# A change to a kernel

A Trainium2 kernel in Tile. Each change is traced through the code before it is run; then its result is given, and at the end why.

## The inputs

From the reference program:

~~~python
D_MODEL = 1024
BATCH = 1
SEQ = 4096
DEPTH = 1
MIX_WIDTH = D_MODEL
GLA_HEADS = 4
GLA_WIDTH = MIX_WIDTH // 2
GLA_DV = GLA_WIDTH // GLA_HEADS
GLA_DK = GLA_DV // 2
GLA_QK = GLA_HEADS * GLA_DK
GLA_GATE_RANK = 16
GLA_GATE_NORM = 16.0
GDN_HEADS = 4
GDN_WIDTH = MIX_WIDTH - GLA_WIDTH
GDN_DK = GDN_WIDTH // GDN_HEADS
GDN_DV = GDN_DK
CONV_WIDTH = 4
CHUNK = 64
LN_EPS = 1e-5
RMS_EPS = 1e-6
ALPHA = (2.0 * DEPTH) ** 0.25
BETA_INIT = (8.0 * DEPTH) ** -0.25
IN_SIZES = (
    GLA_QK,
    GLA_QK,
    GLA_WIDTH,
    GLA_GATE_RANK,
    GLA_WIDTH,
    3 * GDN_WIDTH,
    GDN_HEADS,
    GDN_HEADS,
    GDN_WIDTH,
)
IN_COLS = sum(IN_SIZES)
kernel_name = 'hymba_gla_gdn_deepnorm_adaln'
_first_inputs = setup_inputs
_narrow_inputs = setup_inputs
~~~

The reference program's inputs, by name, type and shape:

~~~text
x: float32 [1, 4096, 1024]
c: float32 [1, 1024]
w_ada: float32 [1, 1024, 3072]
b_ada: float32 [1, 3072]
w_in: float32 [1, 1024, 3608]
gla_w_gate_up: float32 [1, 16, 256]
gla_b_gate: float32 [1, 256]
gla_norm_w: float32 [1, 128]
gdn_conv_w: float32 [1, 4, 1536]
gdn_a_log: float32 [1, 4]
gdn_dt_bias: float32 [1, 4]
gdn_norm_w: float32 [1, 128]
w_out: float32 [1, 1024, 1024]
ln_w: float32 [1, 1024]
ln_b: float32 [1, 1024]
~~~

## The kernel

This version passes the check below. Parts that the changes do not touch are left out, as marked.

~~~python
import math
from contextlib import ExitStack
import numpy as np
import concourse.bass as bass
import concourse.bacc as _bacc
import concourse.tile as _tile
from concourse import mybir
from concourse.masks import make_identity
from concourse._compat import with_exitstack
from concourse.bass_utils import run_bass_kernel_spmd as _run
F32 = mybir.dt.float32
F32R = mybir.dt.float32r
AF = mybir.ActivationFunctionType
ALU = mybir.AluOpType
PSUM = bass.MemoryType.PSUM
DRAM = bass.MemoryType.DRAM
P = 128
D = 1024
KT = D // P
TB = 512
ALPHA = 2.0 ** 0.25
RMS_EPS = 1e-6
LN_EPS = 1e-5
@with_exitstack
def tile_hybrid(ctx, tc, xp, x, c, wada, bada, w_gla, w_vl, w_gdn, w_out, wup, bgate,
                gla_nw, convw, a_log, dt_bias, gdn_nw, ln_w, ln_b, out):
    nc = tc.nc
    T = out.shape[0]
    NB = T // TB
    NCH = T // P
    mul, add, sub = ALU.mult, ALU.add, ALU.subtract
    ysp = nc.dram_tensor("y_spill", (NB, 4, P, 2, TB), F32).ap()
    hsp = nc.dram_tensor("h_spill", (NB, KT, P, 2, TB), F32).ap()
    dsp = nc.dram_tensor("d_spill", (2, NB, 8 * P), F32).ap()
    wsp = nc.dram_tensor("w_spill", (2, 4, P, 2, D), F32).ap()
    lrsp = nc.dram_tensor("lr_spill", (NB, 80, TB), F32).ap()
    usp = nc.dram_tensor("u_spill", (2, NB, 4, 8, 32, 32), F32).ap()
    rsp = nc.dram_tensor("r_spill", (2, NB, 4, 8, 32, 32), F32).ap()
    const = ctx.enter_context(tc.tile_pool(name="const", bufs=1))
    wpool = ctx.enter_context(tc.tile_pool(name="wpool", bufs=8))
    lnp = ctx.enter_context(tc.tile_pool(name="lnp", bufs=2))
    hpool = ctx.enter_context(tc.tile_pool(name="hpool", bufs=9))
    xpool = ctx.enter_context(tc.tile_pool(name="xpool", bufs=3))
    banks = {}
    def share_banks(ph, n):
        banks["proj"] = ph.enter_context(tc.tile_pool(name="pproj", bufs=n, space=PSUM))
        banks["work"] = ph.enter_context(tc.tile_pool(name="pwork", bufs=8 - n, space=PSUM))
    def proj_psum():
        return banks["proj"].tile([P, TB], F32, name="pp", tag="pp")
    def work_psum():
        return banks["work"].tile([P, TB], F32, name="pw", tag="pw")
    def tt(out, a, b, op):
        nc.vector.tensor_tensor(out=out, in0=a, in1=b, op=op)
    def stt(out, a, s, b, op0, op1):
        nc.vector.scalar_tensor_tensor(out=out, in0=a, scalar=s, in1=b, op0=op0, op1=op1)
    last_table = [None]
    def keep_after(ins, other, reason):
        tc.add_manual_dep(ins.ins, other.ins.name,
                          mybir.DependencyInfo(mybir.DependencyClass.NoSync, mybir.DependencyReason.DATA),
                          reason=reason)
    def in_order(ins):
        if last_table[0] is not None:
            keep_after(ins, last_table[0], "table order")
        last_table[0] = ins
    last_mm, side_after = [None], [None]
    def pe(ins):
        if side_after[0] is not None:
            keep_after(ins, side_after[0], "woven order")
        else:
            last_mm[0] = ins
    def mm(out, lhsT, rhs, start, stop):
        pe(nc.tensor.matmul(out, lhsT=lhsT, rhs=rhs, start=start, stop=stop))
    def transpose(out, in_, identity):
        pe(nc.tensor.transpose(out, in_=in_, identity=identity))
    def act(out, in_, func, **kw):
        ins = nc.scalar.activation(out=out, in_=in_, func=func, **kw)
        if func in (AF.Exp, AF.Ln, AF.Silu):
            in_order(ins)
    def load_table():
        in_order(nc.scalar.preload_act_table_set("natural_log_exp_and_others"))
    def load_silu():
        in_order(nc.scalar.preload_act_table_set("silu_and_others"))
    def copy_a(out, in_):
        nc.scalar.copy(out=out, in_=in_)
    ident = const.tile([P, P], F32, name="ident")
    make_identity(nc, ident)
    onecol = const.tile([P, 1], F32, name="onecol")
    nc.gpsimd.memset(onecol, 1.0)
    zerocol = const.tile([P, 1], F32, name="zerocol")
    nc.gpsimd.memset(zerocol, 0.0)
    lnepscol = const.tile([P, 1], F32, name="lnepscol")
    nc.gpsimd.memset(lnepscol, LN_EPS)
    half, minus_half = (const.tile([P, 8], F32, name=n) for n in ("half", "minus_half"))
    nc.gpsimd.memset(half, 0.5)
    nc.gpsimd.memset(minus_half, -0.5)
    grow = const.tile([P, D], F32, name="grow")
    def load_const(ap, shape, name):
        t = const.tile(shape, F32, name=name)
        nc.sync.dma_start(out=t, in_=ap)
        return t
    bada_sb = load_const(bada, [P, 24], "bada_sb")
    modc = const.tile([P, 24], F32, name="modc")
    def mod_col(cb, wt, j, k):
        t = 8 * j + k
        mc = modc[:, t:t + 1]
        nc.vector.scalar_tensor_tensor(out=wt, in0=wt, scalar=1.0, in1=cb, op0=mul, op1=mul, accum_out=mc)
        stt(mc, mc, 0.0 if j == 0 else 1.0, bada_sb[:, t:t + 1], add, add)
    def load_small():
        return (load_const(bgate, [P, 2], "bgate_sb"),
                load_const(gla_nw, [P, 1], "gnw"), load_const(gdn_nw, [P, 1], "dnw"),
                load_const(convw, [P, 12, 4], "convw_sb"),
                load_const(a_log.to_broadcast([P, 4]), [P, 4], "alog_sb"),
                load_const(dt_bias.to_broadcast([P, 4]), [P, 4], "dtb_sb"))
    def prep_w(src, scale=None):
        raw = xpool.tile([P, 1024], F32, name="raw", tag="x")
        nc.sync.dma_start(out=raw, in_=src)
        w = wpool.tile([P, 2, 1024], F32R, name="w", tag="w")
        if scale is None:
            copy_a(w[:, 0], raw)
            tt(w[:, 1], raw, w[:, 0].bitcast(F32), sub)
        else:
            act(w[:, 0], raw, AF.Copy, scale=scale)
            stt(w[:, 1], raw, scale, w[:, 0].bitcast(F32), mul, sub)
        return w
    def raw_out(i):
        raw = xpool.tile([P, 1024], F32, name="wo_raw", tag="x")
        nc.sync.dma_start(out=raw, in_=w_out[i // 4, i % 4])
        return raw
    def keep_out(i, raw):
        raw3 = raw.rearrange("p (k n) -> p k n", k=2)
        tt(raw3, raw3, grow[:, (i // 4) * TB:(i // 4) * TB + TB].unsqueeze(1).to_broadcast([P, 2, TB]), mul)
        hi = xpool.tile([P, 1024], F32R, name="wo_hi", tag="x")
        copy_a(hi, raw)
        lo = xpool.tile([P, 1024], F32R, name="wo_lo", tag="x")
        tt(lo, raw, hi.bitcast(F32), sub)
        nc.sync.dma_start(out=wsp[i // 4, i % 4][:, 0], in_=hi.bitcast(F32))
        nc.sync.dma_start(out=wsp[i // 4, i % 4][:, 1], in_=lo.bitcast(F32))
    def load_out(hf, i):
        w = wpool.tile([P, 2, 1024], F32R, name="w", tag="w")
        nc.sync.dma_start(out=w.bitcast(F32), in_=wsp[hf, i])
        return w
    def pair(pool):
        return pool.tile([P, 2, TB], F32R, name="h", tag="h")
    def halves(pool):
        def room(k):
            t = pair(pool)
            return t[:, 0], t[:, 1]
        return room
    def split(src, room):
        hi, lo = room
        copy_a(hi, src)
        tt(lo, src, hi.bitcast(F32), sub)
        return hi, lo
    def mod_split(xt, k):
        j = k % 2
        nc.vector.tensor_scalar(out=xt[:, j], in0=xt[:, j], scalar1=modc[:, 8 + k:9 + k],
                                scalar2=modc[:, k:k + 1], op0=mul, op1=add)
        t = pair(hpool)
        return split(xt[:, j], (t[:, 0], t[:, 1])), t
    def keep_h(b, tiles):
        for k, t in enumerate(tiles):
            nc.sync.dma_start(out=hsp[b, k], in_=t.bitcast(F32))
    def make_h(b):
        h, tiles = [], []
        for kk in range(4):
            xt = xpool.tile([P, 2, TB], F32, name="xt", tag="x")
            nc.sync.dma_start(out=xt, in_=xp[b, kk])
            for j in range(2):
                parts, t = mod_split(xt, 2 * kk + j)
                h.append(parts)
                tiles.append(t)
        keep_h(b, tiles)
        return h
    def load_h(b):
        h = []
        for k in range(KT):
            t = pair(hpool)
            nc.sync.dma_start(out=t.bitcast(F32), in_=hsp[b, k])
            h.append((t[:, 0], t[:, 1]))
        return h
    def mm3(ps, lhs, rhs, first, last):
        mm(ps, lhsT=lhs[0], rhs=rhs[0], start=first, stop=False)
        mm(ps, lhsT=lhs[0], rhs=rhs[1], start=False, stop=False)
        mm(ps, lhsT=lhs[1], rhs=rhs[0], start=False, stop=last)
    def proj_k(ps, w, h, k):
        cs = slice(k * P, (k + 1) * P)
        mm3(ps, (w[:, 0, cs], w[:, 1, cs]), h[k], k == 0, k == KT - 1)
    def weave(side, main):
        busy = True
        last_mm[0] = None
        while True:
            side_after[0] = last_mm[0] if busy else None
            n = next(side, None)
            side_after[0] = None
            if n is None:
                break
            for _ in range(n):
                busy = busy and next(main, main) is not main
        for _ in main:
            pass
    def power(pool, x, e, name):
        y = pool.tile([P, 8], F32, name=name, tag=name)
        nc.gpsimd.tensor_tensor(out=y, in0=x, in1=e, op=ALU.pow)
        return y
    abt = const.tile([P, NCH, 8], F32, name="abt")
    NC2 = 2 * NCH
    def gtile(name, dt=F32):
        return const.tile([P, 2, NC2], dt, name=name)
    beta, dmid, dneg, ed, edl, een = (gtile(n) for n in ("beta", "dmid", "dneg", "ed", "edl", "een"))
    def gate_scalars():
        tmp4 = xpool.tile([P, 8, P], F32, name="tmp4", tag="x")
        mle = tmp4[:, 0]
        nc.gpsimd.memset(mle, 1.0)
        nc.gpsimd.affine_select(out=mle, in_=mle, compare_op=ALU.is_ge, fill=0.0, base=0,
                                pattern=[[1, P]], channel_multiplier=-1)
        def v4(x):
            return x.rearrange("p q (n h) -> p n q h", h=2)
        def tmp(i):
            return tmp4[:, i, 0:2 * NC2].rearrange("p (q n) -> p q n", q=2)
        a_ = tmp(1)
        dtb4 = dtb_sb.rearrange("p (q h) -> p q h", q=2)
        ab_a = abt[:, :, 0:4].rearrange("p n (q h) -> p n q h", q=2)
        ab_b = abt[:, :, 4:8].rearrange("p n (q h) -> p n q h", q=2)
        tt(v4(a_), ab_a, dtb4.unsqueeze(1).to_broadcast([P, NCH, 2, 2]), add)
        sp = tmp(2)
        load_table()
        act(sp, a_, AF.Abs)
        act(sp, sp, AF.Exp, scale=-1.0)
        act(sp, sp, AF.Ln, bias=onecol)
        stt(sp.rearrange("p q n -> p (q n)"), a_.rearrange("p q n -> p (q n)"), 0.0,
            sp.rearrange("p q n -> p (q n)"), ALU.max, add)
        nega = tmp4[:, 4, 0:4]
        act(nega, alog_sb, AF.Exp)
        nc.vector.tensor_scalar_mul(out=nega, in0=nega, scalar1=-1.0)
        g_ = tmp(3)
        tt(v4(g_), v4(sp), nega.rearrange("p (q h) -> p q h", q=2).unsqueeze(1).to_broadcast([P, NCH, 2, 2]), mul)
        nc.vector.tensor_copy(out=v4(beta), in_=ab_b)
        act(beta, beta, AF.Exp, scale=-1.0)
        nc.vector.tensor_scalar_add(out=beta, in0=beta, scalar1=1.0)
        nc.vector.reciprocal(out=beta, in_=beta)
        gf = g_.rearrange("p q n -> p (q n)")
        pd = work_psum()
        mm(pd[:, 0:2 * NC2], lhsT=mle, rhs=gf, start=True, stop=True)
        act(ed.rearrange("p q n -> p (q n)"), pd[:, 0:2 * NC2], AF.Exp)
        pl = work_psum()
        mm(pl[:, 0:2 * NC2], lhsT=onecol.to_broadcast([P, P]), rhs=gf, start=True, stop=True)
        act(edl.rearrange("p q n -> p (q n)"), pl[:, 0:2 * NC2], AF.Exp)
        mgt = tmp4[:, 6]
        nc.vector.tensor_scalar(out=mgt, in0=mle, scalar1=-1.0, scalar2=1.0, op0=mul, op1=add)
        pn = work_psum()
        mm(pn[:, 0:2 * NC2], lhsT=mgt, rhs=gf, start=True, stop=True)
        act(een.rearrange("p q n -> p (q n)"), pn[:, 0:2 * NC2], AF.Exp)
        nc.vector.tensor_scalar_add(out=mle[0:P // 2], in0=mle[0:P // 2], scalar1=-1.0)
        pm = work_psum()
        mm(pm[:, 0:2 * NC2], lhsT=mle, rhs=gf, start=True, stop=True)
        nc.vector.tensor_copy(out=dmid.rearrange("p q n -> p (q n)"), in_=pm[:, 0:2 * NC2])
        nc.vector.tensor_scalar_mul(out=dneg, in0=dmid, scalar1=-1.0)
        pt = work_psum()
        transpose(pt[:, 0:P], in_=dmid.rearrange("p q n -> p (q n)"), identity=ident)
        rows = tmp4[:, 5]
        copy_a(rows, pt[:, 0:P])
        nc.sync.dma_start(out=dsp.rearrange("t b (n c) -> (t b n) c", c=P), in_=rows)
    with ExitStack() as ph:
        share_banks(ph, 3)
        gp = ph.enter_context(tc.tile_pool(name="gla", bufs=1))
        gp2 = ph.enter_context(tc.tile_pool(name="gla2", bufs=2))
        cb = gp.tile([P, D], F32, name="cb")
        nc.sync.dma_start(out=cb, in_=c.to_broadcast([P, D]))
        m64 = gp.tile([P, 64], F32, name="m64")
        nc.gpsimd.memset(m64, 1.0)
# ... lines 271 to 274 left out
        rmask = gp.tile([P, TB], F32, name="rmask")
        nc.gpsimd.memset(rmask, 1.0)
        nc.gpsimd.memset(rmask.rearrange("p (n c) -> p n c", c=64)[:, :, 0:1], 0.0)
        wvl = gp.tile([P, 2, KT, 280], F32R, name="wvl")
        def prep_wvl(i):
            raw = gp.tile([P, D], F32, name="raw", tag="o")[:, 0:560].rearrange("p (k n) -> p k n", k=2)
            nc.sync.dma_start(out=raw, in_=w_vl[:, 2 * i:2 * i + 2])
            copy_a(wvl[:, 0, 2 * i:2 * i + 2], raw)
            nc.gpsimd.tensor_tensor(out=wvl[:, 1, 2 * i:2 * i + 2], in0=raw,
                                    in1=wvl[:, 0, 2 * i:2 * i + 2].bitcast(F32), op=sub)
        w80 = gp.tile([80, 256], F32R, name="w80")
        lrt = gp.tile([P, 4, 80], F32R, name="lrt")
        nc.gpsimd.memset(lrt.bitcast(F32), 0.0)
        def prep_up():
            raw = xpool.tile([P, D], F32, name="raw", tag="x")[0:80, 0:256]
            nc.gpsimd.memset(raw, 0.0)
            for r in range(3):
                nc.sync.dma_start(out=raw[32 * r:32 * r + 16], in_=wup)
            nc.vector.tensor_copy(out=w80, in_=raw)
            tt(w80[32:64], raw[32:64], w80[32:64].bitcast(F32), sub)
        def v_out(t, b, VS, g, ps):
            copy_a(VS[0:64, g, 0, :], ps[0:64, 0:256])
            copy_a(VS[64:128, g, 1, :], ps[64:128, 0:256])
            if t == 0:
                lr2 = lrt[:, g, 0:64].rearrange("p (r c) -> p r c", r=2)[:, :, 0:16]
                nc.vector.tensor_copy(out=lr2, in_=ps[:, 256:272].unsqueeze(1).to_broadcast([P, 2, 16]))
                tt(lrt[:, g, 64:80], ps[:, 256:272], lrt[:, g, 0:16].bitcast(F32), sub)
                nc.vector.tensor_copy(out=abt[:, 4 * b + g, :], in_=ps[:, 272:280])
        def lr_rows(t, b):
            lr = gp.tile([80, TB], F32R, name="lr", tag="lr")
            if t == 0:
                pt = work_psum()
                for g in range(4):
                    transpose(pt[0:80, g * P:(g + 1) * P], in_=lrt[:, g].bitcast(F32), identity=ident)
                copy_a(lr, pt[0:80])
            else:
                raw = gp.tile([P, TB], F32, name="lr_raw", tag="la")[0:80]
                nc.sync.dma_start(out=raw, in_=lrsp[b])
                copy_a(lr, raw)
            return lr
        def decays(t, lr):
            z = work_psum()
            mm(z, lhsT=w80[:, t * P:(t + 1) * P], rhs=lr, start=True, stop=True)
            la = gp.tile([P, TB], F32, name="la", tag="la")
            act(la, z, AF.Abs, bias=bgate_sb[:, t:t + 1])
            mz = gp.tile([P, TB], F32, name="mz", tag="mz")
            nc.vector.tensor_scalar(out=mz, in0=z, scalar1=bgate_sb[:, t:t + 1], scalar2=0.0,
                                    op0=add, op1=ALU.min)
            load_table()
            act(la, la, AF.Exp, scale=-1.0)
            act(la, la, AF.Ln, bias=onecol)
            tt(mz, mz, la, sub)
            bc = gp.tile([P, TB], F32, name="bc", tag="bc")
            nc.vector.tensor_tensor_scan(out=bc, data0=rmask, data1=mz, initial=0.0, op0=mul, op1=add)
            bc3 = bc.rearrange("p (n c) -> p n c", c=64)
            e2 = gp.tile([P, 8, 64], F32, name="e2", tag="e2")
            tt(e2, bc3, bc3[:, :, 31:32].to_broadcast([P, 8, 64]), sub)
            e1 = gp.tile([P, 8, 64], F32, name="e1", tag="la")
            act(e1, e2, AF.Exp, scale=1.0 / 16)
            e3 = gp.tile([P, 4, 2, 64], F32, name="e3", tag="e3")
            act(e3.rearrange("p g r c -> p (g r c)"), bc, AF.Exp, scale=1.0 / 16)
            act(e2, e2, AF.Exp, scale=-1.0 / 16)
            e4 = gp.tile([P, 8, 64], F32, name="e4", tag="e4")
            tt(e4, bc3[:, :, 63:64].to_broadcast([P, 8, 64]), bc3, sub)
            act(e4, e4, AF.Exp, scale=1.0 / 16)
            return e1, e2, e3, e4
        def from_q(qp, W, e1, e3):
# ... lines 342 to 356 left out
        def scale_k(kp, e2, e4):
            tt(e2, kp.rearrange("p (n c) -> p n c", c=64), e2, mul)
            tt(e4, kp.rearrange("p (n c) -> p n c", c=64), e4, mul)
            return e2, e4
        def from_k(kt_, kh, qt, W):
# ... lines 362 to 368 left out
            khf = kh.rearrange("p n c -> p (n c)")
            pt = work_psum()
            for g in range(4):
                transpose(pt[:, g * P:(g + 1) * P], in_=khf[:, g * P:(g + 1) * P], identity=ident)
            pt4 = pt.rearrange("p (g h c) -> p g h c", g=4, h=2)
            copy_a(W[0:64, :, 0, :, 0:64], pt4[0:64])
            copy_a(W[64:128, :, 1, :, 64:128], pt4[64:128])
            mb = m64.unsqueeze(1).to_broadcast([P, 4, 64])
            for hh in range(2):
                tt(W[0:64, :, 0, hh, 64:128], pas[hh][0:64, 0:4], mb[0:64], mul)
                tt(W[64:128, :, 1, hh, 0:64], pas[hh][64:128, 0:4], mb[64:128], mul)
        def values(t, b, wv, h, VS):
            nw = 256 if t else 280
            vps = [proj_psum() for _ in range(2)]
            for k in range(KT):
                for j in range(2):
                    values_k(vps[j][:, 0:nw], wv, h, k, j)
                yield
            for j in range(2):
                v_out(t, b, VS, j, vps[j])
            for g in range(2, 4):
                ps = proj_psum()
                for k in range(KT):
                    values_k(ps[:, 0:nw], wv, h, k, g)
                    if k % 2:
                        yield
                v_out(t, b, VS, g, ps)
        def values_k(ps, wv, h, k, g):
            ts_ = slice(g * P, (g + 1) * P)
            mm3(ps, (h[k][0][:, ts_], h[k][1][:, ts_]), (wv(0, k), wv(1, k)), k == 0, k == KT - 1)
        def chunks(W, VS, VS_next, o, ss):
            for n in range(8):
                g, r = n // 2, n % 2
                pm = work_psum()
                for hh in range(2):
                    mm(pm[:, hh * P:(hh + 1) * P], lhsT=W[:, g, r, hh, :],
                                     rhs=VS[:, g, r, hh * P:(hh + 1) * P], start=True, stop=True)
                if r == 0:
                    nc.vector.tensor_copy(out=VS[0:64, g, 1, :], in_=pm[0:64, 0:256])
                    copy_a(o[64:128, g, :], pm[64:128, 0:256])
                else:
                    if g < 3:
                        nc.vector.tensor_copy(out=VS[64:128, g + 1, 0, :], in_=pm[64:128, 0:256])
                    elif VS_next is not None:
                        nc.vector.tensor_copy(out=VS_next[64:128, 0, 0, :], in_=pm[64:128, 0:256])
                    copy_a(o[0:64, g, :], pm[0:64, 0:256])
                    sq = gp2.tile([P, 2, P], F32, name="sq", tag="sq")
                    o2 = o[:, g].rearrange("p (h v) -> p h v", h=2)
                    nc.gpsimd.tensor_tensor(out=sq, in0=o2, in1=o2, op=mul)
                    nc.vector.tensor_reduce(out=ss[:, 2 * g:2 * g + 2], in_=sq, op=add, axis=mybir.AxisListType.X)
                yield 2
        def finish(b, t, o, ss, sg):
            o8 = o.rearrange("p g (h v) -> p (g h) v", h=2)
            nc.vector.tensor_scalar(out=ss, in0=ss, scalar1=1.0 / P, scalar2=RMS_EPS, op0=mul, op1=add)
            rs = power(gp2, ss, minus_half, "rs")
            tt(o8, o8, rs.unsqueeze(2).to_broadcast([P, 8, P]), mul)
            yield 10
            for hh in range(2):
                po = work_psum()
                for g in range(4):
                    transpose(po[:, g * P:(g + 1) * P], in_=o8[:, 2 * g + hh], identity=ident)
                yield 1
                po4 = po.rearrange("p (g r c) -> p g r c", g=4, r=2)
                sg4 = sg[:, hh].rearrange("p (g r c) -> p g r c", g=4, r=2)
                for r in range(2):
                    stt(sg4[:, :, r, :], po4[:, :, 1 - r, :], gnw, sg4[:, :, r, :], mul, mul)
            nc.sync.dma_start(out=ysp[b, t], in_=sg)
        def weights():
            v = [prep_w(w_gla[8 + s]) for s in range(2)]
            return (lambda p, k: v[k // 4][:, p, (k % 4) * 256:(k % 4) * 256 + 256], prep_w(w_gla[6], scale=0.125),
                    prep_w(w_gla[7]), [prep_w(w_gla[10 + s]) for s in range(2)])
        small = []
        def first_block():
            h, tiles, wt = [], [], {}
            ps = [proj_psum() for _ in range(3)] + [work_psum() for _ in range(8 - 3)]
            xt = None
            for k in range(KT):
                mt = gp2.tile([P, 2, D], F32, name="mt", tag=("W", "VS")[k % 2])
                nc.sync.dma_start(out=mt, in_=wada[0:16].rearrange("(j k) p d -> k p j d", j=2)[k])
                if k % 2 == 0:
                    xt = xpool.tile([P, 2, TB], F32, name="xt", tag="x")
                    nc.sync.dma_start(out=xt, in_=xp[0, k // 2])
                    prep_wvl(k // 2)
                for j in range(2):
                    mod_col(cb, mt[:, j], j, k)
                if k in (0, 1):
                    wt[2 + k] = prep_w(w_gla[4 + k])
                if k == 2:
                    wt[0] = prep_w(w_gla[0], scale=0.125)
                    small.extend(load_small())
                if k == 3:
                    wt[1] = prep_w(w_gla[1])
                    prep_up()
                parts, t = mod_split(xt, k)
                h.append(parts)
                tiles.append(t)
            keep_h(0, tiles)
            for k in range(KT):
                for g in range(4):
                    values_k(ps[g][:, 0:280], wvl0, h, k, g)
                for i in range(4):
                    proj_k(ps[4 + i], wt[i], h, k)
            return h, wt, ps
        def wvl0(p, k):
            return wvl[:, p, k]
        def last_gates():
            for k in range(KT):
                wt = xpool.tile([P, D], F32, name="wt", tag="x")
                nc.sync.dma_start(out=wt, in_=wada[16 + k])
                mod_col(cb, wt, 2, k)
            for hf in range(2):
                pg = work_psum()
                for k in range(4):
                    kk = 16 + 4 * hf + k
                    mm(pg[:, k * P:(k + 1) * P], lhsT=modc[:, kk:kk + 1].to_broadcast([P, P]),
                                     rhs=ident, start=True, stop=True)
                copy_a(grow[:, hf * TB:(hf + 1) * TB], pg)
        def block(t, b, h, W, VS, sg, first):
            ahead = (t, b) == (1, NB - 1)
            if ahead:
                ws.extend(prep_w(w_gdn[i]) for i in range(2))
            if first is None:
                yield from values(t, b, wv, h, VS)
                if ahead:
                    ws.extend(prep_w(w_gdn[i]) for i in range(2, 4))
            else:
                for g in range(4):
                    v_out(t, b, VS, g, first[g])
            lr = lr_rows(t, b)
            e1, e2, e3, e4 = decays(t, lr)
            load_silu()
            pq, pk = (proj_psum(), proj_psum()) if first is None else first[4:6]
            if first is None:
                for k in range(KT):
                    proj_k(pq, wq, h, k)
                    yield
            qt = from_q(pq, W, e1, e3)
            if first is None:
                for k in range(KT):
                    proj_k(pk, wk, h, k)
                    yield
            kt_, kh = scale_k(pk, e2, e4)
            if t == 0:
                nc.sync.dma_start(out=lrsp[b], in_=lr.bitcast(F32))
            pg = [proj_psum() for _ in range(2)] if first is None else first[6:8]
            if first is None:
                for k in range(KT):
                    for hh in range(2):
# ... lines 517 to 519 left out
                    yield
            else:
                from_k(kt_, kh, qt, W)
            for hh in range(2):
                act(sg[:, hh], pg[hh], AF.Silu)
        def before(st, VS):
            o = gp.tile([P, 4, 256], F32, name="o", tag="o")
            ss = gp2.tile([P, 8], F32, name="ss", tag="ss")
            yield 2
            yield from chunks(st["W"], st["VS"], VS, o, ss)
            yield from finish(st["b"], st["t"], o, ss, st["sg"])
        h, ws0, first = first_block()
        bgate_sb, gnw, dnw, convw_sb, alog_sb, dtb_sb = small
        wv, wq, wk, wg = wvl0, ws0[0], ws0[1], [ws0[2], ws0[3]]
        prev = None
        ws = []
        for it in range(2 * NB + 1):
            t, b = divmod(it, NB)
            new = it < 2 * NB
            if new:
                sg = gp2.tile([P, 2, TB], F32, name="sg", tag="sg")
                W = gp2.tile([P, 4, 2, 2, P], F32, name="W", tag="W")
                VS = gp2.tile([P, 4, 2, 256], F32, name="VS", tag="VS")
                if b == 0:
                    nc.gpsimd.memset(VS[64:128, 0, 0, :], 0.0)
            weave(before(prev, VS if b > 0 and new else None) if prev else iter(()),
                  block(t, b, h, W, VS, sg, first if it == 0 else None) if new else iter(()))
            if new:
                prev = dict(b=b, t=t, W=W, VS=VS, sg=sg)
                if it == 2:
                    last_gates()
                if it == NB:
                    gate_scalars()
                h = make_h(it + 1) if it + 1 < NB else load_h((it + 1) % NB)
                if it == NB - 1:
                    wv, wq, wk, wg = weights()
                elif it == 2 * NB - 1:
                    ws.extend(prep_w(w_gdn[i]) for i in range(4, 8))
    def load_y(b, room):
        y = []
        for kk in range(4):
            yt = xpool.tile([P, 2, TB], F32, name="yt", tag="x")
            nc.sync.dma_start(out=yt, in_=ysp[b, kk])
            y += [split(yt[:, j], room(2 * kk + j)) for j in range(2)]
        return y
    def load_ln(pool, rows):
        got = []
        for ap, tag in rows:
            w = pool.tile([P, D], F32, name=tag + "_ln", tag=tag)
            nc.sync.dma_start(out=w, in_=ap.to_broadcast([P, D]))
            got.append(w)
        return got
    def take(gen, n):
        for _ in range(n):
            if next(gen, gen) is gen:
                return
            yield
    def out_block(b, y, xres, lnw_sb, lnb_sb):
        for g in range(4):
            r0 = b * TB + g * P
            ts_ = slice(g * P, (g + 1) * P)
            xt = xres(g)
            nc.sync.dma_start(out=xt, in_=x[r0:r0 + P])
            st6 = lnp.tile([P, 2, 6], F32, name="st6", tag="st6")
            ps = [proj_psum() for _ in range(2)]
# ... lines 585 to 595 left out
            mv = lnp.tile([P, 2], F32, name="mv", tag="mv")
            nc.vector.bn_aggr(out=mv, in_=st6)
            rl = lnp.tile([P, 1], F32, name="rl", tag="rl")
            act(rl, mv[:, 1:2], AF.Ln, bias=lnepscol)
            act(rl, rl, AF.Exp, scale=-0.5)
            for cs in [slice(0, D)] if r0 + P < T else [slice(0, TB), slice(TB, D)]:
                stt(xt[:, cs], xt[:, cs], mv[:, 0:1], lnw_sb[:, cs], sub, mul)
                stt(xt[:, cs], xt[:, cs], rl, lnb_sb[:, cs], mul, add)
                nc.sync.dma_start(out=out[r0:r0 + P, cs], in_=xt[:, cs])
    with ExitStack() as ph:
        share_banks(ph, 3)
        de = ph.enter_context(tc.tile_pool(name="gdne", bufs=2))
        kqp = ph.enter_context(tc.tile_pool(name="gdnkq", bufs=2))
        dp = ph.enter_context(tc.tile_pool(name="gdn", bufs=1))
        dp2 = ph.enter_context(tc.tile_pool(name="gdn2", bufs=2))
        Rt = dp.tile([P, 8, P], F32, name="Rt")
        nc.gpsimd.memset(Rt, 0.0)
        TP = dp.tile([P, 8, 64], F32, name="TP")
        nc.gpsimd.memset(TP, 0.0)
        T64, Pb = TP[0:64], TP
        halo = dp.tile([P, 6, 3], F32, name="halo")
        def conv(t, b, i, ps):
            u = de.tile([P, TB + 3], F32, name="u", tag="u")
            if b == 0:
                nc.gpsimd.memset(u[:, 0:3], 0.0)
            else:
                nc.gpsimd.tensor_copy(out=u[:, 0:3], in_=halo[:, i])
            copy_a(u[:, 3:], ps)
            nc.gpsimd.tensor_copy(out=halo[:, i], in_=u[:, TB:TB + 3])
            cw = convw_sb[:, (4, 0, 8)[i // 2] + 2 * t + i % 2]
            a = de.tile([P, TB], F32, name="cacc", tag="c2", bufs=3)
            act(a, ps, AF.Copy, scale=cw[:, 3:4])
            for j in (2, 1, 0):
                stt(a, u[:, j:j + TB], cw[:, j:j + 1], a, mul, add)
            return a
        def decay_tiles(t, b, E):
            c0 = 8 * b
            nc.sync.dma_start(out=E.rearrange("p n c -> p (n c)"), in_=dsp[t, b:b + 1].to_broadcast([P, 8 * P]))
            load_table()
            for cc in range(2):
                ns = slice(4 * cc, 4 * cc + 4)
                Ec = E[:, ns, :]
                nc.gpsimd.affine_select(out=Ec, in_=Ec, compare_op=ALU.is_ge, fill=-1e30, base=0,
                                        pattern=[[0, 4], [1, P]], channel_multiplier=-1)
                for n in range(4 * cc, 4 * cc + 4):
                    act(E[:, n], E[:, n], AF.Exp, bias=dneg[:, t, c0 + n:c0 + n + 1])
        def sumsq(KQ, which, name):
            acc = dp2.tile([P, 8], F32, name=name, tag=name, bufs=4)
            banks = []
            for cc in range(2):
                pk = work_psum()
                for j in range(4):
                    transpose(pk[:, j * P:(j + 1) * P], in_=KQ[j % 2][:, 2 * cc + j // 2, which, :],
                                        identity=ident)
                for j in range(4):
                    jk = dp.tile([P, P], F32, name="jk", tag="jk")
                    act(jk, pk[:, j * P:(j + 1) * P], AF.Square, accum_out=acc[:, 4 * cc + j:4 * cc + j + 1])
                banks.append(pk)
            nc.vector.tensor_scalar_add(out=acc, in0=acc, scalar1=RMS_EPS)
            return acc, banks
        def key_side(st):
            t, c0, KQ = st["t"], 8 * st["b"], st["KQ"]
            ssk, kps = sumsq(KQ, 0, "ssk")
            f_ = dp2.tile([P, 8], F32, name="f_", tag="f_")
            nc.vector.reciprocal(out=f_, in_=ssk)
            tt(f_, f_, beta[:, t, c0:c0 + 8], mul)
            fe = dp2.tile([P, 8], F32, name="fe", tag="fe")
            tt(fe, f_, een[:, t, c0:c0 + 8], mul)
            kdec = dp2.tile([P, 8, P], F32, name="kdec", tag="kdec")
            for cc in range(2):
                tt(kdec[:, 4 * cc:4 * cc + 4, :], kps[cc].rearrange("p (n c) -> p n c", c=P),
                   fe[:, 4 * cc:4 * cc + 4].unsqueeze(2).to_broadcast([P, 4, P]), mul)
            yield 2
            s = power(dp2, ssk, half, "s")
            st.update(f_=f_, kdec=kdec, s=s)
        def gram(st):
            t, b, KQ, E, f_ = (st[n] for n in ("t", "b", "KQ", "E", "f_"))
            AQ = dp2.tile([P, 8, 2, P], F32, name="AQ", tag="AQ")
# ... lines 674 to 686 left out
            U = dp.tile([P, 32, 32], F32, name="U", tag="EU")
            for rg in range(4):
                nc.sync.dma_start(out=U[32 * rg:32 * rg + 32], in_=usp[t, b].rearrange("bl n c i -> (bl n) c i"))
            R = dp.tile([P, 8, 32], F32, name="R", tag="R")
# ... lines 691 to 695 left out
            for c_ in range(31):
                mc, w_ = c_ // 4 + 1, 31 - c_
                tp = dp.tile([P, 8, 32], F32, name="tp", tag="tp")
# ... lines 699 to 703 left out
            Rd = dp.tile([P, 8, 32], F32, name="Rd", tag="Rd")
            for bl in range(4):
                nc.sync.dma_start(out=Rd[32 * bl:32 * bl + 32],
                                  in_=rsp[t, b].rearrange("rg m (bl n) i -> bl m rg (n i)", bl=4)[bl])
            eq, _ = sumsq(KQ, 1, "ssq")
            nc.vector.tensor_scalar_mul(out=eq, in0=eq, scalar1=RMS_EPS * P)
            st.update(AQ=AQ, Rd=Rd, eq=eq)
            yield 4
        def inverse_head(st):
            Rd = st["Rd"]
            Td = dp.tile([P, 8, 32], F32, name="Td", tag="Td")
            nc.vector.transpose(out=Td.rearrange("p n i -> p (n i)"), in_=Rd.rearrange("p n i -> p (n i)"))
            for bl in range(4):
                bs = slice(32 * bl, 32 * bl + 32)
                nc.gpsimd.tensor_copy(out=Rt[bs, :, bs], in_=Rd[bs])
            for bl in range(2):
                bs = slice(32 * bl, 32 * bl + 32)
                copy_a(T64[bs, :, bs], Td[bs])
            st["Td"] = Td
        def inverse(st):
            AQ, Rd, Td = st["AQ"], st["Rd"], st["Td"]
            Pa = dp.tile([P, 8, 32], F32, name="Pa", tag="Pa")
            def bank():
                return work_psum().rearrange("p (n c) -> p n c", n=8)[:, :, 0:32]
            q = [slice(32 * i, 32 * i + 32) for i in range(4)]
            pp = [bank() for _ in range(2)]
            for j in range(8):
                for i in range(2):
                    top, bot = q[2 * i], q[2 * i + 1]
                    mm(pp[i][bot, j], lhsT=AQ[top, j, 0, bot], rhs=Td[top, j], start=True, stop=True)
            for i in range(2):
                copy_a(Pa[q[2 * i + 1]], pp[i][q[2 * i + 1]])
            yield 2
            pr, pt = [bank() for _ in range(2)], bank()
            for j in range(8):
                for i in range(2):
                    top, bot = q[2 * i], q[2 * i + 1]
                    mm(pr[i][top, j], lhsT=Pa[bot, j], rhs=Rd[bot, j], start=True, stop=True)
                mm(pt[q[1], j], lhsT=Rd[q[1], j], rhs=Pa[q[1], j], start=True, stop=True)
            act(T64[q[1], :, q[0]], pt[q[1]], AF.Copy, scale=-1.0)
            for i in range(2):
                act(Rt[q[2 * i], :, q[2 * i + 1]], pr[i][q[2 * i]], AF.Copy, scale=-1.0)
            yield 2
            pp = work_psum().rearrange("p (n c) -> p n c", n=8)
            for j in range(8):
                mm(pp[64:128, j], lhsT=AQ[0:64, j, 0, 64:128], rhs=T64[:, j], start=True, stop=True)
            copy_a(Pb[64:128], pp[64:128])
            yield 2
            pr = work_psum().rearrange("p (n c) -> p n c", n=8)
            for j in range(8):
                mm(pr[0:64, j], lhsT=Pb[64:128, j], rhs=Rt[64:128, j, 64:128], start=True, stop=True)
            act(Rt[0:64, :, 64:128], pr[0:64], AF.Copy, scale=-1.0)
        def new_values(st):
            vT, s = st["vT"], st["s"]
            vp = st["vp"] = dp.tile([P, 8, P], F32, name="vp", tag="vp")
            for cc in range(2):
                pv = work_psum()
                for j in range(4):
                    ch = 2 * cc + j // 2
                    transpose(pv[:, j * P:(j + 1) * P], in_=vT[j % 2][:, ch * P:(ch + 1) * P], identity=ident)
                tt(vp[:, 4 * cc:4 * cc + 4, :], pv.rearrange("p (n c) -> p n c", c=P),
                   s[:, 4 * cc:4 * cc + 4].unsqueeze(2).to_broadcast([P, 4, P]), mul)
                yield 1
        def scan(st, ch):
            AQ, kdec, KQ, t, vp, ss = (st[n] for n in ("AQ", "kdec", "KQ", "t", "vp", "ss"))
            S = state[0]
# ... lines 770 to 775 left out
            zr = dp.tile([P, 2, P], F32, name="zr", tag="zr")
# ... lines 777 to 782 left out
            z = dp.tile([P, 2, P], F32, name="z", tag="z")
# ... lines 784 to 793 left out
            Sn = dp2.tile([P, 2, P], F32, name="S", tag="S")
# ... lines 795 to 801 left out
            for j in js:
                jk = dp.tile([P, P], F32, name="jk", tag="jk")
# ... lines 804 to 819 left out
        def zero_state():
            S = dp2.tile([P, 2, P], F32, name="S", tag="S")
            nc.gpsimd.memset(S, 0.0)
            return S
        def qk_products(st, h):
            for i in range(4):
                ps = proj_psum()
                for k in range(KT):
                    proj_k(ps, ws[i], h, k)
                    if (st["t"], st["b"], k) == (1, 0, 4):
                        ws[4 + i] = prep_w(w_gdn[12 + i])
                    yield
                a = conv(st["t"], st["b"], i, ps)
                act(st["KQ"][i % 2][:, :, i // 2, :], a.rearrange("p (n c) -> p n c", c=P), AF.Silu)
                st["there"] = i + 1
        def vg_products(st, h):
            for i in range(4, 6):
                ps = proj_psum()
                for k in range(KT):
                    proj_k(ps, ws[i], h, k)
                    if (st["t"], st["b"]) == (0, NB - 1) and k in (0, 4):
                        ws[2 * i - 8 + k // 4] = prep_w(w_gdn[2 * i + k // 4])
                    yield
                act(st["vT"][i % 2], conv(st["t"], st["b"], i, ps), AF.Silu)
            ps = [proj_psum() for _ in range(2)]
            for k in range(KT):
                for hh in range(2):
                    proj_k(ps[hh], ws[6 + hh], h, k)
                yield
            for hh in range(2):
                act(st["sg"][:, hh], ps[hh], AF.Silu)
        def first_half(new, last, done):
            if done is not None:
                yield from norm_gate(done)
            if last is not None:
                yield from new_values(last)
            if new is not None:
                while new.get("there", 0) < 2:
                    yield 1
                decay_tiles(new["t"], new["b"], new["E"])
                if last is not None:
                    inverse_head(last)
                yield 8
                yield from key_side(new)
            elif last is not None:
                inverse_head(last)
                yield 3
            if last is not None:
                yield 4 if done is not None else 10
                yield from inverse(last)
        def second_half(new, last):
            if last is not None:
                last["ss"] = dp2.tile([P, 8], F32, name="ss", tag="ss")
            if new is not None:
                yield 5
                yield from gram(new)
            if last is not None:
                for ch in range(4):
                    yield from scan(last, ch)
        state = [None]
        sts = {}
        for it in range(2 * NB + 2):
            t, b = divmod(it, NB)
            new, last, done = None, sts.get(it - 1), sts.pop(it - 2, None)
            if it < 2 * NB:
                new = sts[it] = dict(t=t, b=b)
                new["KQ"] = [kqp.tile([P, 4, 2, P], F32, name="KQ", tag=f"KQ{j}") for j in range(2)]
                new["E"] = dp.tile([P, 8, P], F32, name="E", tag="EU")
            if last is not None and last["b"] == 0:
                state[0] = dp2.tile([P, 2, P], F32, name="S", tag="S")
                nc.gpsimd.memset(state[0], 0.0)
            if it == 2 * NB:
                lnw_sb, = load_ln(dp2, [(ln_w, "kdec")])
                lnb_sb, = load_ln(dp, [(ln_b, "EU")])
                load_table()
                xr = dp2.tile([P, 2, D], F32, name="xr", tag="AQ")
                xr = [xr[:, 0], xr[:, 1]]
                def xres0(g):
                    if g in (1, 2):
                        return xr[g - 1]
                    return (dp2 if g else xpool).tile([P, D], F32, name="xr", tag="sg" if g else "x")
                late = out_block(0, y0, xres0, lnw_sb, lnb_sb)
            if it == 2 * NB + 1:
                def y1_room(k):
                    if k < 4:
                        got = kqp.tile([P, 2, TB], F32R, name="y1", tag=f"KQ{k % 2}")
                    elif k == 4:
                        got = dp2.tile([P, 4, TB], F32R, name="y1", tag="AQ")
# ... lines 908 to 911 left out
                    elif k == 6:
                        got = dp2.tile([P, 2, TB], F32R, name="y1", tag="kdec")
                    else:
                        return [dp.tile([P, TB], F32R, name="y1", tag=f"vT{j}") for j in range(2)]
# ... lines 916 to 925 left out
            if new:
                new["vT"] = [dp.tile([P, TB], F32, name="vT", tag=f"vT{j}") for j in range(2)]
                new["sg"] = dp2.tile([P, 2, TB], F32, name="sg", tag="sg")
# ... lines 929 to 934 left out
        xr = dp2.tile([P, 2, D], F32, name="xr", tag="AQ")
        xr = [xr[:, 0], xr[:, 1]]
        for n, _ in enumerate(out_block(1, y1, xres0, lnw_sb, lnb_sb)):
            if n == 16:
                y = load_y(2, halves(hpool))
    with ExitStack() as ph:
        share_banks(ph, 3)
        ypool = ph.enter_context(tc.tile_pool(name="ypool", bufs=8))
        fp = ph.enter_context(tc.tile_pool(name="fin", bufs=1))
        fp2 = ph.enter_context(tc.tile_pool(name="fin2", bufs=3))
        lnw_sb, lnb_sb = load_ln(fp, [(ln_w, "lnw"), (ln_b, "lnb")])
        def xres(g):
            return fp2.tile([P, D], F32, name="xres", tag="xres")
# ... lines 948 to 951 left out
def _layout(inputs):
    f = {k: np.asarray(v) for k, v in inputs.items()}
    x = f["x"][0]
    T = x.shape[0]
    NB = T // TB
    xp = np.ascontiguousarray(x.reshape(NB, TB, 4, 2, P).transpose(0, 2, 4, 3, 1))
# ... lines 958 to 962 left out
    def cols(name, i):
        a = sizes[name][0] + i * P
        return w_in[:, a:a + P].reshape(KT, P, P).transpose(1, 0, 2).reshape(P, 1024)
# ... lines 966 to 987 left out
def kernel(**inputs):
    arrays = _layout(inputs)
    T = arrays[1][1].shape[0]
    nc = _bacc.Bacc("TRN2", target_bir_lowering=False, num_devices=1)
    aps = [nc.dram_tensor(n, a.shape, mybir.dt.from_np(a.dtype), kind="ExternalInput").ap() for n, a in arrays]
    out = nc.dram_tensor("out_0_dram", (T, D), F32, kind="ExternalOutput").ap()
    with _tile.TileContext(nc) as tc:
        tile_hybrid(tc, *aps, out)
    nc.finalize() if not nc.is_finalized() else None
    r = _run(nc, [{n: a for n, a in arrays}], core_ids=[0])
    return np.asarray(r.results[0]["out_0_dram"]).reshape(1, T, D)
~~~

## The check

Each version is built for the chip and then run in the instruction-level simulator with its race detector on. The run must end, and the outputs must be finite and agree with the reference within bounds. A version can fail by a data race, a semaphore race, a deadlock, NaN or inf, wrong values, a read of memory that it has not written, or a refusal by the build. The simulator fills memory that was never written with NaN and refuses most reads of bytes that still belong to an earlier tile. Tile gives a tile its slot at its first write; tiles of one tag take their slots in the order in which the code first writes them, while other ready work may be reordered; a deadlock over slots is found when the kernel is built.

## Change 1, to the kernel above

~~~diff
--- before.py
+++ after.py
@@ -153,18 +153,20 @@
         return hi, lo
     def mod_split(xt, k):
         j = k % 2
-        nc.vector.tensor_scalar(out=xt[:, j], in0=xt[:, j], scalar1=modc[:, 8 + k:9 + k],
-                                scalar2=modc[:, k:k + 1], op0=mul, op1=add)
+        act(xt[:, j], xt[:, j], AF.Identity, scale=modc[:, 8 + k:9 + k], bias=modc[:, k:k + 1])
         t = pair(hpool)
         return split(xt[:, j], (t[:, 0], t[:, 1])), t
     def keep_h(b, tiles):
         for k, t in enumerate(tiles):
             nc.sync.dma_start(out=hsp[b, k], in_=t.bitcast(F32))
-    def make_h(b):
+    def load_x(b, kk):
+        xt = xpool.tile([P, 2, TB], F32, name="xt", tag="x")
+        nc.sync.dma_start(out=xt, in_=xp[b, kk])
+        return xt
+    def make_h(b, ahead=()):
         h, tiles = [], []
         for kk in range(4):
-            xt = xpool.tile([P, 2, TB], F32, name="xt", tag="x")
-            nc.sync.dma_start(out=xt, in_=xp[b, kk])
+            xt = ahead[kk] if kk < len(ahead) else load_x(b, kk)
             for j in range(2):
                 parts, t = mod_split(xt, 2 * kk + j)
                 h.append(parts)
@@ -261,7 +263,7 @@
         copy_a(rows, pt[:, 0:P])
         nc.sync.dma_start(out=dsp.rearrange("t b (n c) -> (t b n) c", c=P), in_=rows)
     with ExitStack() as ph:
-        share_banks(ph, 3)
+        share_banks(ph, 4)
         gp = ph.enter_context(tc.tile_pool(name="gla", bufs=1))
         gp2 = ph.enter_context(tc.tile_pool(name="gla2", bufs=2))
         cb = gp.tile([P, D], F32, name="cb")
@@ -308,9 +310,7 @@
                     transpose(pt[0:80, g * P:(g + 1) * P], in_=lrt[:, g].bitcast(F32), identity=ident)
                 copy_a(lr, pt[0:80])
             else:
-                raw = gp.tile([P, TB], F32, name="lr_raw", tag="la")[0:80]
-                nc.sync.dma_start(out=raw, in_=lrsp[b])
-                copy_a(lr, raw)
+                nc.sync.dma_start(out=lr.bitcast(F32), in_=lrsp[b])
             return lr
         def decays(t, lr):
             z = work_psum()
@@ -396,7 +396,7 @@
         def values_k(ps, wv, h, k, g):
             ts_ = slice(g * P, (g + 1) * P)
             mm3(ps, (h[k][0][:, ts_], h[k][1][:, ts_]), (wv(0, k), wv(1, k)), k == 0, k == KT - 1)
-        def chunks(W, VS, VS_next, o, ss):
+        def chunks(W, VS, VS_next, o, ss, steps):
             for n in range(8):
                 g, r = n // 2, n % 2
                 pm = work_psum()
@@ -416,7 +416,7 @@
                     o2 = o[:, g].rearrange("p (h v) -> p h v", h=2)
                     nc.gpsimd.tensor_tensor(out=sq, in0=o2, in1=o2, op=mul)
                     nc.vector.tensor_reduce(out=ss[:, 2 * g:2 * g + 2], in_=sq, op=add, axis=mybir.AxisListType.X)
-                yield 2
+                yield steps
         def finish(b, t, o, ss, sg):
             o8 = o.rearrange("p g (h v) -> p (g h) v", h=2)
             nc.vector.tensor_scalar(out=ss, in0=ss, scalar1=1.0 / P, scalar2=RMS_EPS, op0=mul, op1=add)
@@ -437,10 +437,10 @@
             v = [prep_w(w_gla[8 + s]) for s in range(2)]
             return (lambda p, k: v[k // 4][:, p, (k % 4) * 256:(k % 4) * 256 + 256], prep_w(w_gla[6], scale=0.125),
                     prep_w(w_gla[7]), [prep_w(w_gla[10 + s]) for s in range(2)])
-        small = []
+        small, x_next = [], []
         def first_block():
             h, tiles, wt = [], [], {}
-            ps = [proj_psum() for _ in range(3)] + [work_psum() for _ in range(8 - 3)]
+            ps = [work_psum() for _ in range(4)] + [proj_psum() for _ in range(4)]
             xt = None
             for k in range(KT):
                 mt = gp2.tile([P, 2, D], F32, name="mt", tag=("W", "VS")[k % 2])
@@ -462,6 +462,7 @@
                 parts, t = mod_split(xt, k)
                 h.append(parts)
                 tiles.append(t)
+            x_next.extend(load_x(1, kk) for kk in range(2))
             keep_h(0, tiles)
             for k in range(KT):
                 for g in range(4):
@@ -526,7 +527,7 @@
             o = gp.tile([P, 4, 256], F32, name="o", tag="o")
             ss = gp2.tile([P, 8], F32, name="ss", tag="ss")
             yield 2
-            yield from chunks(st["W"], st["VS"], VS, o, ss)
+            yield from chunks(st["W"], st["VS"], VS, o, ss, 2 if st["t"] else 3)
             yield from finish(st["b"], st["t"], o, ss, st["sg"])
         h, ws0, first = first_block()
         bgate_sb, gnw, dnw, convw_sb, alog_sb, dtb_sb = small
@@ -550,7 +551,7 @@
                     last_gates()
                 if it == NB:
                     gate_scalars()
-                h = make_h(it + 1) if it + 1 < NB else load_h((it + 1) % NB)
+                h = make_h(it + 1, x_next if it == 0 else ()) if it + 1 < NB else load_h((it + 1) % NB)
                 if it == NB - 1:
                     wv, wq, wk, wg = weights()
                 elif it == 2 * NB - 1:
@@ -631,14 +632,16 @@
         def decay_tiles(t, b, E):
             c0 = 8 * b
             nc.sync.dma_start(out=E.rearrange("p n c -> p (n c)"), in_=dsp[t, b:b + 1].to_broadcast([P, 8 * P]))
-            load_table()
             for cc in range(2):
                 ns = slice(4 * cc, 4 * cc + 4)
                 Ec = E[:, ns, :]
                 nc.gpsimd.affine_select(out=Ec, in_=Ec, compare_op=ALU.is_ge, fill=-1e30, base=0,
                                         pattern=[[0, 4], [1, P]], channel_multiplier=-1)
-                for n in range(4 * cc, 4 * cc + 4):
-                    act(E[:, n], E[:, n], AF.Exp, bias=dneg[:, t, c0 + n:c0 + n + 1])
+        def decay_exps(t, b, E):
+            c0 = 8 * b
+            load_table()
+            for n in range(8):
+                act(E[:, n], E[:, n], AF.Exp, bias=dneg[:, t, c0 + n:c0 + n + 1])
         def sumsq(KQ, which, name):
             acc = dp2.tile([P, 8], F32, name=name, tag=name, bufs=4)
             banks = []
@@ -733,7 +736,7 @@
                     mm(pp[i][bot, j], lhsT=AQ[top, j, 0, bot], rhs=Td[top, j], start=True, stop=True)
             for i in range(2):
                 copy_a(Pa[q[2 * i + 1]], pp[i][q[2 * i + 1]])
-            yield 2
+            yield 3
             pr, pt = [bank() for _ in range(2)], bank()
             for j in range(8):
                 for i in range(2):
@@ -867,6 +870,8 @@
             if last is not None:
                 yield 4 if done is not None else 10
                 yield from inverse(last)
+            if new is not None:
+                decay_exps(new["t"], new["b"], new["E"])
         def second_half(new, last):
             if last is not None:
                 last["ss"] = dp2.tile([P, 8], F32, name="ss", tag="ss")
~~~

### Trace

1. The hunks, in order.
 - `mod_split`: the vector `tensor_scalar` becomes a ScalarE `act(..., AF.Identity, scale=..., bias=...)`, in place on `xt[:, j]`, with columns of `modc` as operands.
 - `load_x` is split out of `make_h`, which gains `ahead=()`. Pool `xpool`, tag "x", 3 slots.
 - GLA phase: `share_banks(ph, 4)`, so 4 proj and 4 work banks, in place of 3 and 5.
 - `lr_rows`, t=1: the DMA goes directly into `lr.bitcast(F32)`. The "la"-tagged `lr_raw` goes.
 - `chunks` yields `steps`, which is 3 when the previous block has t=0, else 2.
 - `x_next` list. `first_block` takes 4 work banks, then 4 proj banks, and loads two tiles of block 1 ahead of `keep_h(0, tiles)`. `make_h(it + 1, x_next if it == 0 else ())` uses them.
 - GDN phase: the exps of `decay_tiles` move to `decay_exps`, called at the end of `first_half`.
 - `inverse`: first yield 2 becomes 3.

2. The Identity activation. The Trainium skill (ScalarE: Activation LUTs) gives ACTIVATE as `func(scale * in + bias)`, with scale and bias as immediates or `[128,1]` per-partition pointers. `modc[:, 8 + k:9 + k]` and `modc[:, k:k + 1]` are [P,1] in SBUF, so they are legal. The old form computed `xt*scale + shift`; the new one computes the same with one rounding. Writers: `mod_col(cb, mt[:, j], j, k)` writes columns k and 8+k before `mod_split(xt, k)` in the same trip of `first_block`; for later blocks both were written long before. These are tracked tile accesses, so the cross-engine wait is generated.

3. Does Identity disturb the table order? `act` chains only Exp, Ln and Silu. The same page lists identity among the filler functions found in every set, so it is served whether the log/exp or silu set is active. Closed.

4. Can the two early x tiles clog the three "x" slots? First writes in `first_block`: xt(0), raw w_gla[4]; raw w_gla[5]; xt(1), raw w_gla[0]; raw w_gla[1], raw of `prep_up`; xt(2) at k=4; xt(3) at k=6; then `x_next[0]`, `x_next[1]`. When the last two come, earlier readers are all traced: `mod_split` for k=0..7 precedes the `extend`. Each new tile waits only on work written before it. `keep_h(0, tiles)` comes after on the sync queue and reads tiles made before; nothing that frees a slot for `x_next` needs it.

5. Between the `extend` and the first reads stands `block(0, 0, ...)` with `first` set. Its printed parts use `gp`, `gp2` and PSUM: `lr_rows` at t=0 uses `work_psum`, `decays` uses "la", "mz", "bc" and so on. `last_gates` runs at it=2 and `gate_scalars` at it=NB=8. So `make_h(1, x_next)` is the next printed user of "x": kk=0 and 1 take the ready tiles, kk=2 takes the third slot, kk=3 waits for kk=0 to be read. `load_x(1, kk)` loads `xp[1, kk]`, which is what `make_h(1)` would load. At it=1 and later `ahead` is empty. No stale data.

6. PSUM in `first_block`. `ps[0:4]` are the work banks for values; `ps[4:8]` are the proj banks for q, k and the gates: 8 tiles on 8 banks. In `block`, `v_out(t, b, VS, g, first[g])` reads all four work banks before `lr_rows` asks for one, so each is free by then. `first[4:6]` and `first[6:8]` live in proj until `from_q`, `scale_k` and the Silu acts. The next proj requests come in block (0,1), after those reads in the code. No circular wait.

7. Are four work banks enough later? `chunks` writes and reads `pm` before each yield, so none is held across a yield. `finish` holds one `po` across `yield 1`. The main side uses `pt` in `lr_rows`, then `z`; `from_k` has `pas[0]`, `pas[1]` and `pt`. Lines of `from_q` and `from_k` are left out; what is printed indexes `pas` by `hh` in 0..1, with each a view of one bank. The worst printed overlap is po + pas[0] + pas[1] + pt = 4, which fits. `gate_scalars` makes five in turn (pd, pl, pn, pm, pt), each read before the next is asked for.

8. Does the slower weave push `finish` into a worse place? Main steps of an ordinary block: values 8 + 4 + 4 = 16, q 8, k 8, gates 8, total 40. Side at t=0: 2 + 8·3 = 26, then 10 gives 36, then 1 and 1 gives 38. Before, it was 2 + 16 + 10 + 2 = 30. So `po` now lies across steps 36 to 38, inside the gate loop, where lines 517 to 519 may hold `from_k`. By step 7 that overlap needs 4 of 4 banks, and `po`'s readers need only `gnw` and the previous block's `sg`, so it drains by itself. If the side were longer than the main, `weave` would still exhaust both.

9. Other tiles under that delay: `W`, `VS` and `sg` have 2 slots. Block it writes one slot while `before(prev, ...)` uses that of it-1; the tiles of it-2 ended in the previous weave. At n=7 `chunks` writes `VS_next[64:128, 0, 0, :]`, while `v_out` writes `VS[0:64, g, 0, :]` and `VS[64:128, g, 1, :]`: disjoint, and the next weave reads both. Closed.

10. `lr_rows` at t=1. `lrsp[b]` was stored at t=0 by `dma_start(out=lrsp[b], in_=lr.bitcast(F32))`, whole [80, TB], from an `lr` that `copy_a` had already written as F32R. The load returns the same bytes, so the dropped copy changed nothing. Source and destination are both F32, so there is no cast on the sync queue; `load_h` fills F32R tiles in this form. "lr" has one slot, freed by the `z` matmul and the store. The "la" sequence becomes la, e1, la, e1; la's last reader, `tt(mz, mz, la, sub)`, precedes e1. Nothing read `lr_raw` elsewhere.

11. `decay_exps`. Who reads E between the affine selects and the exps? `key_side` uses KQ, beta and een; `inverse` uses AQ, Rd, Td, Pa, T64, Pb and Rt. `gram` takes E in `second_half`, after `first_half`. The dispatch lines, in the gaps 916 to 925 and 929 to 934, are left out; `weave`, as printed, runs its side generator to the end, including the code after the last yield. For it=0, `last` is None, and the call is still reached since it tests only `new`.

12. The single "EU" slot: E(new) first written in `decay_tiles`, U in `gram`. E still ends before U by code order, as U follows the products that use E. Bias column `c0 + n` is at most 8·7 + 7 = 63, and `dneg` has NC2 = 64 columns. `exp(-1e30 + dneg)` gives 0, as before.

13. Table order: `load_table()` now sits after the Silu acts traced during the weave. The chain follows the trace, so it has no cycle. Silus following a table load already occurred in this loop; the skill page says a back-end pass puts a load before every activation that needs one. What the left-out dispatch adds is unseen and not needed.

14. `yield 3` in `inverse`: the `pp` banks are read by `copy_a(Pa...)` before it; only Pa and Rt pieces remain live. GDN keeps 3 proj and 5 work banks. No change of data.

15. Weighing: no fault was found. The riskiest new access is the work-bank demand in GLA with four banks, closed by the count po + two pas + pt and by `v_out` reading `first[0:4]` before `lr_rows`. The early x tiles are closed by the absence of another printed "x" user before `make_h(1, x_next)`. The residue lies in left-out lines of `from_q` and `from_k`. The forecast is a pass.

Verdict before the run: it passes the check (chance of passing: 88 in 100).

### Result

The version passed the check. It also gave the right result on a Trainium2 chip.

## Why change 1 passed

A near version deadlocked:

~~~text
DeadlockException: Deadlock detected!
Tile pw_501 (needed by I-502, InstMatmult from kernel.py::74) is waiting for a slot of tag 'pw' (without tag= or offset=, a tile's tag is its name) of pool 'pwork' (bufs=4); all of that tag's slots are held by pw_125, pw_126, pw_127, pw_128.
Tile pp_803 (needed by I-805, InstMatmult from kernel.py::72) is waiting for a slot of tag 'pp' (without tag= or offset=, a tile's tag is its name) of pool 'pproj' (bufs=4); all of that tag's slots are held by pp_622, pp_623, pp_700, pp_738.
[cut]
~~~

From that version to this one:

~~~diff
--- before.py
+++ after.py
@@ -441,5 +441,5 @@
         def first_block():
             h, tiles, wt = [], [], {}
-            ps = [proj_psum() for _ in range(4)] + [work_psum() for _ in range(4)]
+            ps = [work_psum() for _ in range(4)] + [proj_psum() for _ in range(4)]
             xt = None
             for k in range(KT):
~~~

The sharpest risk is in `first_block`: eight PSUM tiles fill all eight banks, while `block` must ask for more work banks before four of the eight can be read. After `v_out`, the t=0 branch of `lr_rows` takes `pt = work_psum()` and `decays` takes `z = work_psum()`. The q, k and gate tiles, `first[4:8]`, are released by code that comes later: `from_q` and `scale_k` need e1 to e4 from `decays`, and the table order keeps the Silu acts that read the gate tiles behind the Exps of `decays`.

The line `ps = [work_psum() for _ in range(4)] + [proj_psum() for _ in range(4)]` puts the value sums in the work banks, and `v_out(t, b, VS, g, first[g])` reads all four before `lr_rows`. The near version swapped the pools. Its work banks then held `first[4:8]`, which fits pw_125 to pw_128, and pw_501 is a request that no slot can serve. The message places its first use at line 74, which by count is the call in `transpose`; the first transposes after `first_block` are those into the `pt` of `lr_rows`. The pp_803 wait is likely a consequence; the message does not say.

In the kernel before the change, five work banks included `first[3]`, which `v_out` freed, so one bank served `pt` and `z`. The message shows a tile that waits because four named tiles hold all the slots; which tiles these are, and which readers would free them, comes from the code.

The trace in hindsight. Step 6 decided it: `v_out` reads all four work banks before `lr_rows` asks for one, exactly the order the near version lost. Step 14 is too narrow where it says that only Pa and Rt pieces remain live: the code after that yield also reads Rd, AQ and T64, all in SBUF, so its conclusion stands. Step 13's place for `load_table()`, after the Silu acts of the weave, rests on the left-out dispatch; if `first_half` is woven against `qk_products`, the last Silu at it=0 is traced after it, which still makes no cycle. The recounts hold: 40 main steps against 38 side steps (30 before), `c0 + n` at most 63 of 64 columns. Step 7's count of four in `from_k`, step 8's placing of `from_k`, step 11's dispatch and step 12's end of E's use rested on left-out lines; the pass settles that those slots do not deadlock.

To carry over. When PSUM banks are split anew between two pools and a first phase fills them all, check for each later request to a pool that at least one of the tiles holding its slots has readers that do not depend on that request.
